# A change to a kernel

A Trainium2 kernel in raw Bass. Each change is traced through the code before it is run; then its result is given, and at the end why.

## The inputs

From the reference program:

~~~python
D_MODEL = 1024
BATCH = 1
SEQ = 512
DEPTH = 2
D_MIX = D_MODEL
D_RNN = D_MIX // 2
RNN_HEADS = 8
RNN_BLOCK = D_RNN // RNN_HEADS
CONV_WIDTH = 4
CONV_PAD = (2, 1)
LRU_C = 8.0
GLA_HEADS = 4
GLA_DV_TOTAL = D_MIX - D_RNN
GLA_DK_TOTAL = GLA_DV_TOTAL // 2
GLA_DV = GLA_DV_TOTAL // GLA_HEADS
GLA_DK = GLA_DK_TOTAL // GLA_HEADS
GLA_RANK = 16
GLA_TAU = 16.0
GLA_CHUNK = 64
D_FF = ((8 * D_MODEL + 2) // 3 + 255) // 256 * 256
D_IN = 2 * D_RNN + 2 * GLA_DK_TOTAL + 2 * GLA_DV_TOTAL + 2 * GLA_RANK
RMS_EPS = 1e-6
kernel_name = 'hymba_rglru_gla_encoder'
_drawn_inputs = setup_inputs
def setup_inputs(seed: int = 0) -> dict:
    key = jax.random.key(seed)
    ks = jax.random.split(key, 24)
    L = DEPTH
    def nrm(k, shape, scale):
        return jax.random.normal(k, shape, jnp.float32) * scale
    def gain(k, shape):
        return 1.0 + nrm(k, shape, 0.02)
    u = jax.random.uniform(ks[10], (L, 2, D_RNN), jnp.float32, minval=0.9, maxval=0.999)
    a = u ** (1.0 / LRU_C)
    lam = jnp.log(a) - jnp.log1p(-a)
    return {
        'x': nrm(ks[0], (BATCH, SEQ, D_MODEL), 1.0),
        'mix_norm_pre': gain(ks[1], (L, D_MODEL)),
        'mix_norm_post': gain(ks[2], (L, D_MODEL)),
        'w_in': nrm(ks[3], (L, D_MODEL, D_IN), D_MODEL ** -0.5),
        'conv_w': nrm(ks[4], (L, CONV_WIDTH, D_RNN), CONV_WIDTH ** -0.5),
        'conv_b': nrm(ks[5], (L, D_RNN), 0.01),
        'lru_w_a': nrm(ks[6], (L, 2, RNN_HEADS, RNN_BLOCK, RNN_BLOCK), RNN_BLOCK ** -0.5),
        'lru_b_a': nrm(ks[7], (L, 2, D_RNN), 0.01),
        'lru_w_x': nrm(ks[8], (L, 2, RNN_HEADS, RNN_BLOCK, RNN_BLOCK), RNN_BLOCK ** -0.5),
        'lru_b_x': nrm(ks[9], (L, 2, D_RNN), 0.01),
        'lru_lambda': lam,
        'rnn_out_norm': gain(ks[11], (L, D_RNN)),
        'gla_w_gate': nrm(ks[12], (L, 2, GLA_RANK, GLA_DK_TOTAL), GLA_RANK ** -0.5),
        'gla_b_gate': nrm(ks[13], (L, 2, GLA_DK_TOTAL), 0.1),
        'gla_out_norm': gain(ks[14], (L, GLA_DV)),
        'w_out': nrm(ks[15], (L, D_MIX, D_MODEL), D_MIX ** -0.5),
        'ffn_norm_pre': gain(ks[16], (L, D_MODEL)),
        'ffn_norm_post': gain(ks[17], (L, D_MODEL)),
        'w_ffn_gate': nrm(ks[18], (L, D_MODEL, D_FF), D_MODEL ** -0.5),
        'w_ffn_up': nrm(ks[19], (L, D_MODEL, D_FF), D_MODEL ** -0.5),
        'w_ffn_down': nrm(ks[20], (L, D_FF, D_MODEL), D_FF ** -0.5),
    }
def setup_inputs(seed=0):
    import zlib
    import numpy as np
    out = dict(_drawn_inputs(seed))
    spreads = {}
    factors = {'lru_b_a': 28.504,
     'lru_b_x': 8.0,
     'rnn_out_norm': 8.666,
     'gla_out_norm': 14.314,
     'ffn_norm_post': 3.333}
    for name, (base, spread) in spreads.items():
        noise = np.random.default_rng([zlib.crc32(name.encode()), seed]).standard_normal(out[name].shape)
        drawn = base * np.exp(spread * noise) if base else spread * noise
        out[name] = __import__('jax').numpy.asarray(drawn.astype(out[name].dtype))
    for name, factor in factors.items():
        out[name] = (out[name] * factor).astype(out[name].dtype)
    return out
~~~

## The kernel

This version passes the check below. Parts that the changes do not touch are left out, as marked.

~~~python
from contextlib import ExitStack
import concourse.bass as bass
from concourse import mybir
ALU = mybir.AluOpType
ACT = mybir.ActivationFunctionType
F32 = mybir.dt.float32
F32R = mybir.dt.float32r
U8 = mybir.dt.uint8
BF16 = mybir.dt.bfloat16
P = 128
EPS = 1e-6
LRU_C = 8.0
TAU = 16.0
CHUNK = 64
EXP_LN = "natural_log_exp_and_others"
SILU = "silu_and_others"
class Signal:
    def __init__(self, sem, per_layer, before=0):
        self.sem, self.per_layer, self.before = sem, per_layer, before
    def after(self, layer, n):
        return layer * self.per_layer + (n + self.before)
def trunk(nc, x, mix_norm_pre, mix_norm_post, w_in, conv_w, conv_b, lru_w_a, lru_b_a, lru_w_x,
          lru_b_x, lru_lambda, rnn_out_norm, gla_w_gate, gla_b_gate, gla_out_norm, w_out,
          ffn_norm_pre, ffn_norm_post, w_ffn_gate, w_ffn_up, w_ffn_down, out):
    LAYERS, D, D_IN = w_in.shape
    SEQ = x.shape[1]
    D_FF = w_ffn_gate.shape[2]
    D_RNN = conv_w.shape[2]
    RANK, DK_ALL = gla_w_gate.shape[2:]
    DV = gla_out_norm.shape[1]
    HEADS = (D - D_RNN) // DV
    DK = DK_ALL // HEADS
    assert (x.shape[0], SEQ, D, D_RNN, DK, DV, RANK) == (1, 512, 1024, 512, 64, 128, 16)
    NC = D // P
    NS = SEQ // P
    NR = D_RNN // P
    NF = D_FF // P
    PAIRS = HEADS // 2
    NDP = 2 * PAIRS
    NCH = SEQ // CHUNK
    LAST = LAYERS - 1
# ... lines 42 to 44 left out
    XR, LR, QK, V, G, GR = 0, NR, NR + 1, NR + 5, NR + 9, NR + 13
    IN_COLS = [c * P for c in range(NR)] + [D_IN - P] + [q0 + c * P for c in range(4)] \
        + [v0 + c * P for c in range(HEADS)] + [g0 + c * P for c in range(HEADS)] \
        + [D_RNN + c * P for c in range(NR)]
    B_OUT = len(IN_COLS)
    B_FF = B_OUT + NC
    B_DOWN = B_FF + 2 * NF
    DOWN_UNITS = [8, 8, NF - 16]
    NB = B_DOWN + 3 * NC
    RAW, SPL = 2, 4
    GAP = SPL - 1
    assert B_OUT % SPL == 1 and NC % SPL == 0 and (2 * NF) % SPL == 0 and (3 * NC) % SPL == 0
    def slot(b, ring):
        return (b if b < B_OUT else b + GAP) % ring
    def loads_before(b):
        return sum(slot(a, RAW) == slot(b, RAW) for a in range(b))
    LOADS = [sum(slot(a, RAW) == s for a in range(NB)) for s in range(RAW)]
    def free_after(b, ring):
        return b if b == B_OUT else b - ring + 1
    rows = {}
    n_rows = 0
# ... lines 66 to 70 left out
    COL_TANH = n_rows
    COL_EXP = n_rows + 2 * NR
    n_cols = n_rows + 4 * NR
    ctx = ExitStack()
    with ctx:
        def sb(name, shape, dt=F32, stack=ctx):
            return stack.enter_context(nc.sbuf_tensor(name, shape, dt))
        def sem(name):
            return ctx.enter_context(nc.semaphore(name))
        def signal(name, per_layer, before=0):
            return Signal(sem(name), per_layer, before)
        xT = sb("xT", [P, NC, SEQ])
        h_hi = sb("h_hi", [P, NC, SEQ], F32R)
        h_lo = sb("h_lo", [P, NC, SEQ], F32R)
        raw = sb("raw", [P, RAW, 8 * P])
        w_hi = sb("w_hi", [P, SPL, 8 * P], F32R)
        w_lo = sb("w_lo", [P, SPL, 8 * P], F32R)
        sq = sb("sq", [P, 2, SEQ])
        y32 = sb("y32", [P, 2, SEQ])
# ... lines 90 to 96 left out
        ones = sb("ones", [P, P])
        mask = sb("mask", [P, 2, P], U8)
        pcol = sb("pcol", [P, LAYERS, n_cols])
        par = sb("par", [P, n_cols])
# ... lines 101 to 108 left out
        def at(first, n):
            return mix[:, first:first + n, :]
        x_r = at(0, 4)
        rnn_r, rnn_i, rnn_t = at(0, 8), at(8, 8), at(16, 8)
# ... lines 113 to 123 left out
        kdec = at(40, 4)
        kdT = kdec.rearrange("p k (t d) -> p k t d", t=NS)
        v = at(44, 4)
        lru_w = at(44, 4).rearrange("p t s -> p (t s)").rearrange(
            "p (g r t j) -> p g r t j", g=2, r=2, t=NR)
        sg = at(48, 4)
        xs = at(0, 8).rearrange("p t s -> p (t s)").rearrange("p (t d) -> p t d", t=NS)
        mask32 = mix[:, 8, 0:2 * P].rearrange("p (d i) -> p d i", d=2)
        prow = mix[0:n_rows, 9, 0:LAYERS * P].rearrange("r (l p) -> r l p", l=LAYERS)
        sp = mix[:, 10, 0:8 * LAYERS * 2 * NR].rearrange("p (n l k) -> p n l k", n=8, l=LAYERS)
        bank = [ctx.enter_context(nc.psum_tensor(f"bank{i}", [P, SEQ], F32)) for i in range(8)]
        X_BANKS = [4, 5]
        FIRST = [0, 1, 2, 3]
        IN_BANKS = FIRST + [4, 5] + (B_OUT - 6) * [0, 1]
        LRU_BANKS = [2, 3, 4, 5]
        T_BANKS = [6, 2, 3, 4]
        U_BANKS = [[2, 3], [4, 5]]
        S_BANKS = [[0, 1], [2, 3]]
        O_BANKS = [6, 4, 5, 0]
        OUT_BANKS = [2, 3, 4, 5]
        DOWN_BANKS = [4, 5]
        STAT = 7
        loaded = [Signal(sem(f"loaded{s}"), 16 * LOADS[s]) for s in range(RAW)]
        hi_made = signal("hi_made", NB)
        lo_made = signal("lo_made", NB, RAW)
        block_used = signal("block_used", NB, SPL)
        s_gain, s_par, s_out = sem("s_gain"), sem("s_par"), sem("s_out")
        s_x = [sem(f"s_x{n}") for n in range(NC // 2)]
        lru_loaded, gla_loaded = signal("lru_loaded", 4 * 16), signal("gla_loaded", 2 * 16)
        const_made, masks_made = sem("const_made"), sem("masks_made")
        gain_turned, par_turned, pcol_made, gain_made, sp_step, sp_exp = (
            sem(n) for n in ("gain_turned", "par_turned", "pcol_made", "gain_made", "sp_step", "sp_exp"))
        x_turned, y_turned, x_odd, y_even, y_odd = (
            sem(n) for n in ("x_turned", "y_turned", "x_odd", "y_even", "y_odd"))
        par_made, lru_zeroed, scores_zeroed = signal("par_made", 2), signal("lru_zeroed", 2), signal("scores_zeroed", 1)
        x_made = signal("x_made", 2 * NC, NC)
        SQ_RNN, SQ_HEAD, SQ_POST, SQ_POST1, N_SQ = 0, 4, 8, 16, 24
        sq_made = signal("sq_made", N_SQ)
        xsq_made, xacc_made = signal("xsq_made", 2 * NC, NC), signal("xacc_made", 2 * (NC - 1), NC - 1)
        ST_HEAD, ST_POST, ST_PRE1, ST_POST1, N_ST = 2, 6, 8, 9, 11
        stat_mm = signal("stat_mm", N_ST)
        stat_read, rstd_made = signal("stat_read", 9, 1), signal("rstd_made", 9)
        H_Y, H_X1, H_X2 = 0, NC, 2 * NC
# ... lines 167 to 171 left out
        ghi_made, glo_made = signal("ghi_made", NF), signal("glo_made", NF)
        conv_step, in_made = signal("conv_step", 4 * NR), signal("in_made", B_OUT)
        lru_mm, lru_sig, tanh_made = signal("lru_mm", 16), signal("lru_sig", 16), signal("tanh_made", 8)
        z_mm, z_abs, z_min, z_exp, z_log = (
# ... lines 176 to 191 left out
        score_mm, score_kept, o_mm = signal("score_mm", 8), signal("score_kept", 8), signal("o_mm", HEADS)
        def chunk_of(d, j):
            return j if d == 0 else NCH - 1 - j
        block = ctx.enter_context(nc.Block())
        @block.sync
        def _(sp_eng):
            def load_block(l, b, s, src, units=8):
                gap = free_after(b, RAW) if isinstance(b, int) else b + (1 - RAW)
                sp_eng.wait_ge(lo_made.sem, lo_made.after(l, gap))
                sp_eng.dma_start(raw[:, s, 0:units * P].rearrange("p (k c) -> p k c", k=units),
                                 src).then_inc(loaded[s].sem, 16)
            def cols(w, l, c):
                return w[l, :, bass.ds(c, P)].rearrange("(k p) c -> p k c", p=P)
            def first_block(l, layer, b):
                load_block(l, b, slot(b, RAW), cols(w_in, layer, IN_COLS[b]))
            def load_x(n):
                part = slice(n * 2 * P, (n + 1) * 2 * P)
                sp_eng.dma_start(xs[:, :, part], x[0, :, part].rearrange("(t p) d -> p t d", p=P)) \
                    .then_inc(s_x[n], 16)
# ... lines 211 to 215 left out
            load_x(NC // 2 - 1)
            for b in range(RAW + 1, SPL):
                first_block(0, 0, b)
            for name, src in (("mix_post", mix_norm_post),
# ... lines 220 to 262 left out
            for half in range(2):
                for t in range(NS):
                    sp_eng.wait_ge(y_odd if t % 2 else y_even, half * NS // 2 + t // 2 + 1)
                    sp_eng.dma_start(out[0, t * P:(t + 1) * P, half * 512:(half + 1) * 512],
                                     xs[:, t, half * 512:(half + 1) * 512]).then_inc(s_out, 16)
            sp_eng.wait_ge(s_out, 16 * 2 * NS)
        @block.gpsimd
        def _(pool):
# ... lines 271 to 287 left out
            def rest(l, b, b_slot, s, units=8):
                pool.wait_ge(hi_made.sem, hi_made.after(l, b + 1))
                pool.wait_ge(block_used.sem, block_used.after(l, b_slot))
                pool.tensor_tensor(w_lo[:, s, 0:units * P], raw[:, s % RAW, 0:units * P],
                                   w_hi[:, s, 0:units * P].bitcast(F32), ALU.subtract).then_inc(lo_made.sem, 1)
            def rest_of(l, b, units=8):
                rest(l, b, free_after(b, SPL), slot(b, SPL), units)
            def sum_squares(l, n_sq, n_acc):
                for c in range(1, NC):
                    pool.wait_ge(xsq_made.sem, xsq_made.after(l, n_sq + c + 1))
                    if c > 1:
                        pool.wait_ge(xacc_made.sem, xacc_made.after(l, n_acc + c - 1))
                    pool.tensor_tensor(y32[:, 0, :], sq[:, 0, :] if c == 1 else y32[:, 0, :], sq[:, c % 2, :],
                                       ALU.add).then_inc(xacc_made.sem, 1)
            def first_blocks(l):
                for b in range(SPL):
                    rest_of(l, b)
# ... lines 305 to 341 left out
        def _(act):
            def head(l, b, s, n_loads, gap, units=8):
                ring = loaded[s % RAW]
                act.wait_ge(ring.sem, ring.after(l, n_loads * 16 + 16))
                act.wait_ge(block_used.sem, block_used.after(l, gap))
                act.activation(w_hi[:, s, 0:units * P], raw[:, s % RAW, 0:units * P],
                               ACT.Copy).then_inc(hi_made.sem, 1)
            def head_of(l, b, units=8):
                head(l, b, slot(b, SPL), loads_before(b), free_after(b, SPL), units)
            def inverse_rms(l, n, mms, features, dst=rstd):
                act.wait_ge(stat_mm.sem, stat_mm.after(l, mms))
                act.activation(dst[:], bank[STAT][:], ACT.Ln, bias=EPS, scale=1.0 / features) \
                    .then_inc(stat_read.sem, 1)
                act.wait_ge(stat_read.sem, stat_read.after(l, n + 1))
                act.activation(dst[:], dst[:], ACT.Exp, scale=-0.5).then_inc(rstd_made.sem, 1)
            def split_x(l, c, n_x, gain):
                act.wait_ge(x_made.sem, x_made.after(l, n_x + c + 1))
                act.activation(h_hi[:, c, :], xT[:, c, :], ACT.Copy, scale=gain).then_inc(y_hi.sem, 1)
            def square_x(l, c, n_acc):
                if c >= 2:
                    act.wait_ge(xacc_made.sem, xacc_made.after(l, n_acc + max(1, c - 2)))
                act.activation(sq[:, c % 2, :], xT[:, c, :], ACT.Square).then_inc(xsq_made.sem, 1)
            def split_and_square_x(l, n_x, n_acc, gain):
                for c in range(NC):
                    split_x(l, c, n_x, gain(c))
                    square_x(l, c, n_acc)
            def split_hi(l, c, n):
                act.wait_ge(y32_made.sem, y32_made.after(l, n + 1))
                act.activation(h_hi[:, c, :], y32[:, c % 2, :], ACT.Copy).then_inc(y_hi.sem, 1)
            def square_of_output(l, c, n_m, n_acc):
                act.wait_ge(m_made.sem, m_made.after(l, n_m + c + 1))
                if c >= 2:
                    act.wait_ge(acc_made.sem, acc_made.after(l, n_acc + c - 1))
                act.activation(sq[:, c % 2, :], m[:, c, :], ACT.Square).then_inc(sq_made.sem, 1)
            def square_of_last(l, psum, n_acc):
                act.wait_ge(block_used.sem, block_used.after(l, NB if n_acc else B_FF))
                act.wait_ge(acc_made.sem, acc_made.after(l, n_acc + NC - 2))
                act.activation(sq[:, (NC - 1) % 2, :], bank[psum][:], ACT.Square) \
                    .then_inc(sq_made.sem, 1)
# ... lines 381 to 398 left out
            with act.Fori(0, LAYERS) as l:
# ... lines 400 to 451 left out
                act.activation(sg, sg, ACT.Silu).then_inc(sgate_made.sem, 1)
                act.wait_ge(in_made.sem, in_made.after(l, B_OUT))
                act.activation(gate_r, gate_r, ACT.Gelu_apprx_tanh).then_inc(gelu_made.sem, 1)
                head_of(l, B_OUT)
                head_of(l, B_OUT + 1)
                act.preload_act_table_set(EXP_LN)
                act.wait_ge(yrnn_made.sem, yrnn_made.after(l, 1))
# ... lines 459 to 462 left out
                inverse_rms(l, 1, ST_HEAD, D_RNN)
                head_of(l, B_OUT + 2)
                head_of(l, B_OUT + 3)
                def square_of_head(h):
                    act.wait_ge(o_mm.sem, o_mm.after(l, h + 1))
                    act.activation(sq[:, h % 2, :], bank[O_BANKS[h]][:], ACT.Square).then_inc(sq_made.sem, 1)
                square_of_head(0)
                square_of_head(1)
                for c in range(NR):
                    split_hi(l, c, c)
                for h in range(HEADS):
                    if h:
                        act.wait_ge(head_scaled.sem, head_scaled.after(l, h))
                    else:
                        act.wait_ge(y32_made.sem, y32_made.after(l, NR))
                    inverse_rms(l, 2 + h, ST_HEAD + h + 1, DV)
                    if h:
                        split_hi(l, NR + h - 1, NR + h - 1)
                    if h + 2 < HEADS:
                        square_of_head(h + 2)
                split_hi(l, NC - 1, NC - 1)
                for c in range(NC):
                    head_of(l, B_OUT + c + SPL)
                    square_of_output(l, c, 0, 0) if c < NC - 1 else square_of_last(l, OUT_BANKS[c % len(OUT_BANKS)], 0)
                inverse_rms(l, 6, ST_POST + 2, D)
                split_and_square_x(l, 0, 0, lambda c: par[:, rows["ffn_pre"] + c:rows["ffn_pre"] + c + 1])
                inverse_rms(l, 7, ST_PRE1 + 1, D, rstd_h)
                act.preload_act_table_set(SILU)
                with act.Fori(0, NF // 2) as i:
                    for j in range(2):
                        f = i * 2 + j
                        b = i * 4 + (B_FF + SPL + 2 * j)
                        loads = [i * 2 + loads_before(B_FF + SPL + 2 * j + n) for n in range(2)]
                        head(l, b, 2 * j, loads[0], b + (1 - SPL))
                        act.wait_ge(gate_scaled.sem, gate_scaled.after(l, f + 1))
                        act.activation(sq[:, j, :], sq[:, j, :], ACT.Silu).then_inc(silu_made.sem, 1)
                        head(l, b + 1, 2 * j + 1, loads[1], b + (2 - SPL))
                        act.wait_ge(g32_made.sem, g32_made.after(l, f + 1))
                        act.activation(g_hi[:, bass.ds(f, 1), :], y32[:, j:j + 1, :], ACT.Copy) \
                            .then_inc(ghi_made.sem, 1)
                for b in range(B_DOWN + SPL, NB):
                    head_of(l, b, DOWN_UNITS[(b - B_DOWN) % 3])
                    c, n = divmod(b - SPL - B_DOWN, 3)
                    if n == 2:
                        square_of_output(l, c, NC, NC - 1)
                act.preload_act_table_set(EXP_LN)
                with act.If(l < LAYERS - 1):
                    head_of(l + 1, 0)
                square_of_output(l, NC - 2, NC, NC - 1)
                with act.If(l < LAYERS - 1):
                    head_of(l + 1, 1)
                    head_of(l + 1, 2)
                square_of_last(l, DOWN_BANKS[(NC - 1) % 2], NC - 1)
                with act.If(l < LAYERS - 1):
                    head_of(l + 1, 3)
# ... lines 518 to 520 left out
            for half in range(2):
                act.wait_ge(y_turned, half + 1)
                for t in range(1, NS, 2):
                    act.activation(xs[:, t, half * 512:(half + 1) * 512], bank[NS * half + t][:], ACT.Copy) \
                        .then_inc(y_odd, 1)
        @block.tensor
        def _(pe):
            def keep_warm(n):
                for _ in range(n):
                    pe.matmul(bank[6][:, 0:P], ones[:], ones[:], start=True, stop=True)
            def passes(psum, s, unit, a_hi, a_lo, first, last):
                hi, lo = (w[:, s, unit * P:(unit + 1) * P] for w in (w_hi, w_lo))
                pe.matmul(psum, hi, a_hi, start=first, stop=False)
                pe.matmul(psum, hi, a_lo, start=False, stop=False)
                return pe.matmul(psum, lo, a_hi, start=False, stop=last)
            def project(l, b, s, psum, n_h=None):
                pe.wait_ge(lo_made.sem, lo_made.after(l, b + 1))
                if n_h is not None:
                    pe.wait_ge(y_lo.sem, y_lo.after(l, n_h))
                for k in range(NC):
                    last = passes(bank[psum][:], s, k, h_hi[:, k, :], h_lo[:, k, :], k == 0, k == NC - 1)
                last.then_inc(block_used.sem, 1)
            def project_first(l, b, n_h, n_acc, n_read):
                early = NC - 2
                for k in range(early):
                    pe.wait_ge(y_lo.sem, y_lo.after(l, n_h + k + 1))
                    for n in range(SPL):
                        if k == 0:
                            pe.wait_ge(lo_made.sem, lo_made.after(l, b + n + 1))
                        passes(bank[FIRST[n]][:], n, k, h_hi[:, k, :], h_lo[:, k, :], k == 0, False)
                stat(l, n_read, y32[:, 0, :], xacc_made.sem, xacc_made.after(l, n_acc), True, True)
                pe.wait_ge(y_lo.sem, y_lo.after(l, n_h + NC))
                for n in range(SPL):
                    for k in range(early, NC):
                        last = passes(bank[FIRST[n]][:], n, k, h_hi[:, k, :], h_lo[:, k, :], False, k == NC - 1)
                    last.then_inc(block_used.sem, 1)
            WARM = 22
            def stat(l, n_read, src, wait_sem, wait_value, first, last):
                if first:
                    pe.wait_ge(stat_read.sem, stat_read.after(l, n_read))
                pe.wait_ge(wait_sem, wait_value)
                pe.matmul(bank[STAT][:], ones[:], src, start=first, stop=last).then_inc(stat_mm.sem, 1)
            def turn4(dst, srcs, size=P):
                for i, src in enumerate(srcs):
                    last = pe.transpose(dst[:, i * P:(i + 1) * P], src, ident[:])
                return last
            pe.wait_ge(const_made, 1)
            pe.matmul(bank[6][:, 0:P], ones[:], ones[:], start=True, stop=True).then_inc(block_used.sem, SPL)
            pe.matmul(bank[6][:, 0:P], ones[:], ones[:], start=True, stop=True).then_inc(z_mm.sem, z_mm.before)
            pe.wait_ge(const_made, 6)
# ... lines 571 to 586 left out
            with pe.Fori(0, LAYERS) as l:
                def project_in(b):
                    if b >= 6:
                        before = max(a for a in range(b) if IN_BANKS[a] == IN_BANKS[b])
                        pe.wait_ge(in_made.sem, in_made.after(l, before + 1))
                    project(l, b, slot(b, SPL), IN_BANKS[b])
                project_first(l, XR, -NC, 0, 0)
                for b in range(LR, V):
# ... lines 595 to 614 left out
                pe.wait_ge(z_abs.sem, z_abs.after(l, NDP))
                for t in range(NS):
                    turn4(bank[T_BANKS[t]], [vT[:, c, t * P:(t + 1) * P] for c in range(HEADS)]) \
                        .then_inc(v_turned.sem, 1)
                for b in range(G, GR):
                    project_in(b)
                def turn_k_dec(k):
                    pe.wait_ge(kdec_made.sem, kdec_made.after(l, k + 1))
                    turn4(bank[T_BANKS[k]], [kdec[:, k, t * P:(t + 1) * P] for t in range(NS)]) \
                        .then_inc(kd_turned.sem, 1)
                def chunk_products(k):
                    d, pair = divmod(k, PAIRS)
                    if k == 0:
                        pe.wait_ge(kd_made.sem, kd_made.after(l, NDP))
                    if k >= 2:
                        pe.wait_ge(state_made.sem, state_made.after(l, (k - 1) * (NCH - 1)))
                    if k != 1:
                        pe.matmul(bank[6][:, 0:1], ones[:], ones[:, 0:1], start=True, stop=True)
                    for j in range(NCH - 1):
                        t, half = divmod(chunk_of(d, j), 2)
                        p0, c0 = CHUNK * half, j // 2 * DV
                        for odd in range(2):
                            last = pe.matmul(bank[U_BANKS[k % 2][j % 2]][DK * odd:DK * odd + DK, c0:c0 + DV],
                                             kdT[p0:p0 + CHUNK, k, t, DK * odd:DK * odd + DK],
                                             v[p0:p0 + CHUNK, t, (2 * pair + odd) * DV:(2 * pair + odd + 1) * DV],
                                             start=True, stop=True)
                    last.then_inc(u_mm.sem, 1)
                def score(h):
                    pair, odd = divmod(h, 2)
                    if h >= 2:
                        pe.wait_ge(score_kept.sem, score_kept.after(l, 2 * (h - 1)))
                    for d in range(2):
                        for t in range(NS):
                            a, b = (z[DK * odd:DK * odd + DK, d * PAIRS + pair, t * P:(t + 1) * P] for z in (ke, qe))
                            last = pe.matmul(bank[S_BANKS[odd][d]][:, t * P:(t + 1) * P], a, b, start=True, stop=True)
                        last.then_inc(score_mm.sem, 1)
                def output(h):
                    pair, odd = divmod(h, 2)
                    dst = bank[O_BANKS[h]]
                    pe.wait_ge(score_kept.sem, score_kept.after(l, 2 * h + 2))
                    for d in range(2):
                        for t in range(NS):
                            pe.matmul(dst[:, t * P:(t + 1) * P], v[:, t, h * DV:(h + 1) * DV],
                                      scores[:, 2 * d + h % 2, t * P:(t + 1) * P],
                                      start=(d == 0 and t == 0), stop=False, skip_group_check=True)
                    for d in range(2):
                        for j in range(NCH - 1):
                            i0 = chunk_of(d, j + 1) * CHUNK
                            last = pe.matmul(dst[:, i0:i0 + CHUNK],
                                             states[DK * odd:DK * odd + DK, d * PAIRS + pair, j, :],
                                             qe[DK * odd:DK * odd + DK, d * PAIRS + pair, i0:i0 + CHUNK],
                                             start=False, stop=(d == 1 and j == NCH - 2), skip_group_check=True)
                    last.then_inc(o_mm.sem, 1)
                def head_stat(h):
                    stat(l, 2 + h, sq[:, h % 2, :], sq_made.sem, sq_made.after(l, SQ_HEAD + h + 1), True, True)
                def project_out(b, ks):
                    for k in ks:
                        pe.wait_ge(y_lo.sem, y_lo.after(l, H_Y + k + 1))
                        last = passes(bank[OUT_BANKS[(b - B_OUT) % len(OUT_BANKS)]][:], slot(b, SPL), k, h_hi[:, k, :], h_lo[:, k, :],
                                      k == 0, k == NC - 1)
                    if k == NC - 1:
                        last.then_inc(block_used.sem, 1)
                pe.wait_ge(v_made.sem, v_made.after(l, NS))
                for k in range(NDP - 1):
                    turn_k_dec(k)
                project_in(GR)
                turn_k_dec(NDP - 1)
                project_in(GR + 1)
                chunk_products(0)
                project_in(GR + 2)
                chunk_products(1)
                project_in(GR + 3)
                chunk_products(2)
                pe.wait_ge(in_made.sem, in_made.after(l, B_OUT))
                score(0)
                chunk_products(3)
                pe.wait_ge(state_made.sem, state_made.after(l, 3 * (NCH - 1)))
                score(1)
                output(0)
                score(2)
                pe.wait_ge(state_made.sem, state_made.after(l, state_made.per_layer))
                output(1)
                stat(l, 1, y32[:, 0, :], yacc_made.sem, yacc_made.after(l, NR - 1), True, True)
                score(3)
                output(2)
                head_stat(0)
                head_stat(1)
                output(3)
                head_stat(2)
                for c in range(3):
                    pe.wait_ge(lo_made.sem, lo_made.after(l, B_OUT + c + 1))
                    if c == 2:
                        pe.wait_ge(head_scaled.sem, head_scaled.after(l, 2))
                    project_out(B_OUT + c, range(NR))
                    if c == 1:
                        head_stat(3)
                for c in range(3):
                    project_out(B_OUT + c, range(NR, NC))
                for b in range(B_OUT + 3, B_FF):
                    if b >= B_OUT + len(OUT_BANKS):
                        pe.wait_ge(m_made.sem, m_made.after(l, b - B_OUT - len(OUT_BANKS) + 1))
                    pe.wait_ge(lo_made.sem, lo_made.after(l, b + 1))
                    project_out(b, range(NC))
                stat(l, 6, y32[:, 0, :], acc_made.sem, acc_made.after(l, NC - 1), True, False)
                stat(l, 6, sq[:, (NC - 1) % 2, :], sq_made.sem, sq_made.after(l, SQ_POST + NC), False, True)
                keep_warm(WARM)
                project_first(l, B_FF, H_X1, NC - 1, 7)
                with pe.Fori(1, NF // 2) as i:
# ... lines 723 to 727 left out
                with pe.Fori(0, NC // 4) as i:
                    for j in range(4):
# ... lines 730 to 732 left out
                        for n, units in enumerate(DOWN_UNITS):
                            pe.wait_ge(lo_made.sem, lo_made.after(l, i * 12 + (B_DOWN + 3 * j + n + 1)))
                            pe.wait_ge(glo_made.sem, glo_made.after(l, k + units - (n == 2)))
                            for u in range(units):
                                if k == NF - 1:
                                    pe.wait_ge(glo_made.sem, glo_made.after(l, NF))
                                last = passes(bank[psum][:], (3 * j + n) % SPL, u, g_hi[:, k, :], g_lo[:, k, :],
                                              k == 0, k == NF - 1)
                                k += 1
                            last.then_inc(block_used.sem, 1)
                stat(l, 8, y32[:, 0, :], acc_made.sem, acc_made.after(l, 2 * (NC - 1)), True, False)
                stat(l, 8, sq[:, (NC - 1) % 2, :], sq_made.sem, sq_made.after(l, SQ_POST1 + NC), False, True)
                keep_warm(WARM)
            for c in range(NC):
                half, i = divmod(c, NC // 2)
                if c % 2:
                    pe.wait_ge(x_odd, c // 2 + 1)
                else:
                    pe.wait_ge(x_made.sem, x_made.after(LAST, NC + c // 2 + 1))
                for t in range(NS):
                    last = pe.transpose(bank[NS * half + t][:, i * P:(i + 1) * P], xT[:, c, t * P:(t + 1) * P], ident[:])
                if i == NC // 2 - 1:
                    last.then_inc(y_turned, 1)
        @block.vector
        def _(dve):
            def rest_of_x(l, c, n, gain):
                dve.wait_ge(y_hi.sem, y_hi.after(l, n + c + 1))
                dve.scalar_tensor_tensor(h_lo[:, c, :], xT[:, c, :], gain, h_hi[:, c, :].bitcast(F32),
                                         ALU.mult, ALU.subtract).then_inc(y_lo.sem, 1)
            dve.memset(carrier[:, 0:1], 0.0).then_inc(m_made.sem, 2)
            dve.memset(carrier[:, 2:3], 0.0).then_inc(z_min.sem, 1)
            dve.wait_ge(const_made, 11)
            dve.tensor_copy(mask[:], mask32).then_inc(masks_made, 1)
            dve.wait_ge(gain_turned, 1)
            dve.tensor_copy(pre_gain[:, 0:LAYERS, :],
# ... lines 768 to 779 left out
            def step(ins):
                done[0] += 1
                ins.then_inc(sp_step, 1)
                dve.wait_ge(sp_step, done[0])
            lam = pcol[:, :, rows["lam"]:rows["lam"] + 2 * NR]
            dve.wait_ge(sp_exp, 2)
            step(dve.tensor_scalar(sp[:, 2], sp[:, 1], 2.0, None, ALU.add))
            step(dve.reciprocal(sp[:, 3], sp[:, 2]))
            step(dve.tensor_tensor(sp[:, 4], sp[:, 1], sp[:, 3], ALU.mult))
            step(dve.tensor_tensor(sp[:, 5], sp[:, 4], sp[:, 4], ALU.mult))
            step(dve.tensor_scalar(sp[:, 6], sp[:, 5], 1.0 / 19, None, ALU.mult))
            for odd in range(17, 1, -2):
                step(dve.scalar_tensor_tensor(sp[:, 6], sp[:, 6], 1.0 / odd, sp[:, 5], ALU.add, ALU.mult))
            step(dve.scalar_tensor_tensor(sp[:, 6], sp[:, 6], 1.0, sp[:, 4], ALU.add, ALU.mult))
            step(dve.tensor_scalar(sp[:, 7], lam, -1.0, 0.0, ALU.mult, ALU.max))
            step(dve.scalar_tensor_tensor(sp[:, 7], sp[:, 6], 2.0, sp[:, 7], ALU.mult, ALU.add))
            dve.tensor_scalar(pcol[:, :, COL_TANH:COL_TANH + 2 * NR], sp[:, 7], LRU_C / 2, None,
                              ALU.mult).then_inc(pcol_made, 1)
            dve.tensor_scalar(pcol[:, :, COL_EXP:COL_EXP + 2 * NR], sp[:, 7], -LRU_C, None,
                              ALU.mult).then_inc(pcol_made, 1)
            dve.wait_ge(pcol_made, LAYERS + 2)
            def col(name, k=0):
                k += rows[name]
                return par[:, k:k + 1]
            def split_lo(l, c, n):
                dve.wait_ge(y_hi.sem, y_hi.after(l, n + 1))
                dve.tensor_tensor(h_lo[:, c, :], y32[:, c % 2, :], h_hi[:, c, :].bitcast(F32),
                                  ALU.subtract).then_inc(y_lo.sem, 1)
            def normalise(l, n, chunks, src, gain, n_rstd):
                dve.wait_ge(rstd_made.sem, rstd_made.after(l, n_rstd + 1))
                for c in range(chunks):
                    if c >= 2:
                        dve.wait_ge(y_lo.sem, y_lo.after(l, n + c - 1))
                    dve.scalar_tensor_tensor(y32[:, c % 2, :], src[:, c, :], col(gain, c), rstd[:],
                                             ALU.mult, ALU.mult).then_inc(y32_made.sem, 1)
                    if c:
                        split_lo(l, c - 1, n + c - 1)
                split_lo(l, chunks - 1, n + chunks - 1)
            def take_output(l, c, b, psum, n, n_sq):
                dve.wait_ge(block_used.sem, block_used.after(l, b + 1))
                if c == NC - 1:
                    dve.wait_ge(sq_made.sem, sq_made.after(l, n_sq + NC))
                dve.tensor_copy(m[:, c, :], bank[psum][:]).then_inc(m_made.sem, 1)
                if c == NC - 1:
                    return
                dve.wait_ge(sq_made.sem, sq_made.after(l, n_sq + c + 1))
                if c == 0:
                    dve.tensor_copy(y32[:, 0, :], sq[:, 0, :]).then_inc(acc_made.sem, 1)
                else:
                    dve.wait_ge(acc_made.sem, acc_made.after(l, n + c))
                    dve.tensor_tensor(y32[:, 0, :], y32[:, 0, :], sq[:, c % 2, :], ALU.add).then_inc(acc_made.sem, 1)
            def scale_branch(c, gain):
                dve.scalar_tensor_tensor(m[:, c, :], m[:, c, :], col(gain, c), rstd[:], ALU.mult, ALU.mult) \
                    .then_inc(m_scaled.sem, 1)
            def add_to_x(l, c, n):
                dve.wait_ge(m_scaled.sem, m_scaled.after(l, n + c + 1))
                dve.tensor_tensor(xT[:, c, :], xT[:, c, :], m[:, c, :], ALU.add).then_inc(x_made.sem, 1)
            def add_branch(l, n, gain, n_rstd, n_h, h_gain):
                dve.wait_ge(rstd_made.sem, rstd_made.after(l, n_rstd + 1))
                dve.wait_ge(m_made.sem, m_made.after(l, n + NC))
                for c in range(NC + 1):
                    if c < NC:
                        scale_branch(c, gain)
                        add_to_x(l, c, n)
                    if c:
                        rest_of_x(l, c - 1, n_h, h_gain(c - 1))
            with dve.Fori(0, LAYERS) as l:
# ... lines 847 to 853 left out
                def take_in(b, dst):
                    rows_ = slice(96, P) if b == LR else slice(0, P)
                    dve.wait_ge(block_used.sem, block_used.after(l, b + 1))
                    dve.tensor_tensor(dst, bank[IN_BANKS[b]][rows_, :], rstd_h[rows_, :],
                                      ALU.mult).then_inc(in_made.sem, 1)
# ... lines 859 to 884 left out
                for k in range(NDP):
                    dve.wait_ge(la_made.sem, la_made.after(l, k + 1))
                    seq = kdec[:, k, :] if k < PAIRS else kdec[:, k, ::-1]
                    dve.tensor_tensor_scan(seq, reset[:], seq, 0.0, ALU.mult, ALU.add).then_inc(b_made.sem, 1)
                    if k == 0:
                        take_in(V + 1, vT[:, 1, :])
                take_in(V + 2, vT[:, 2, :])
                def group(z, d):
                    return z[:, d * NR:(d + 1) * NR, :]
                for d in range(2):
                    dve.wait_ge(r_exp.sem, r_exp.after(l, NR * (d + 1)))
# ... lines 896 to 898 left out
                    dve.tensor_scalar(r, r, -1.0, 1.0, ALU.mult, ALU.add).then_inc(rnn_a.sem, 1)
                    take_in(V + 3, vT[:, 3, :]) if d == 0 else take_in(G, sg[:, 0, :])
                for t in range(NS):
                    dve.wait_ge(v_turned.sem, v_turned.after(l, t + 1))
                    dve.tensor_copy(v[:, t, :], bank[T_BANKS[t]][:]).then_inc(v_made.sem, 1)
                def beta(d):
                    r, t = group(rnn_r, d), group(rnn_t, d)
                    dve.wait_ge(root_made.sem, root_made.after(l, d + 1))
                    dve.wait_ge(rnn_a.sem, rnn_a.after(l, d + 1))
                    dve.scalar_tensor_tensor(t, r, 1.0, t, ALU.add, ALU.mult).then_inc(rnn_beta.sem, 1)
                for k in range(NDP):
                    d, pair = divmod(k, PAIRS)
                    dve.wait_ge(eb_made.sem, eb_made.after(l, k + 1))
                    dve.wait_ge(enb_made.sem, enb_made.after(l, k + 1))
                    last = 0 if d else CHUNK - 1
                    dve.tensor_copy(decay[:, k, :], qe[:, k, :].rearrange("p (n t) -> p n t", t=CHUNK)[:, :, last]) \
                        .then_inc(decay_made.sem, 1)
# ... lines 916 to 921 left out
                    dve.tensor_tensor(chunks[0], chunks[1],
                                      decay[:, k, :].rearrange("p (n o) -> p n o", o=1).to_broadcast([P, NCH, CHUNK]),
                                      ALU.mult).then_inc(kdec_made.sem, 1)
                    if k < 3:
                        take_in(G + 1 + k, sg[:, 1 + k, :])
                    if k == 2:
                        beta(0)
                def make_states(k):
                    dve.wait_ge(u_mm.sem, u_mm.after(l, k + 1))
                    for j in range(NCH - 1):
                        u = bank[U_BANKS[k % 2][j % 2]][:, j // 2 * DV:(j // 2 + 1) * DV]
                        c = chunk_of(k // PAIRS, j)
                        if j == 0:
                            last = dve.tensor_copy(states[:, k, j, :], u)
                        else:
                            dve.wait_ge(state_made.sem, state_made.after(l, k * (NCH - 1) + j))
                            last = dve.scalar_tensor_tensor(states[:, k, j, :], states[:, k, j - 1, :],
                                                            decay[:, k, c:c + 1], u, ALU.mult, ALU.add)
                        last.then_inc(state_made.sem, 1)
                def keep(h):
                    if h >= 2:
                        dve.wait_ge(o_mm.sem, o_mm.after(l, h - 1))
                    for d in range(2):
                        dve.wait_ge(score_mm.sem, score_mm.after(l, 2 * h + d + 1))
                        dve.tensor_copy(carrier[:, 2 * h + d:2 * h + d + 1], ones[:, 0:1])
                        dve.copy_predicated(scores[:, 2 * d + h % 2, :].rearrange("p (t i) -> p t i", t=NS),
                                            mask[:, d:d + 1, :].to_broadcast([P, NS, P]), bank[S_BANKS[h % 2][d]][:].rearrange("p (t i) -> p t i", t=NS)) \
                            .then_inc(score_kept.sem, 1)
                def scans(d):
                    dve.wait_ge(rnn_u[d].sem, rnn_u[d].after(l, 1))
                    for c in range(NR):
                        a, u = (z[:, d * NR + c, :] if d == 0 else z[:, d * NR + c, ::-1] for z in (rnn_r, rnn_i))
                        dve.tensor_tensor_scan(u, a, u, 0.0, ALU.mult, ALU.add).then_inc(scan_made.sem, 1)
                def take_k_dec(k):
                    dve.wait_ge(kd_turned.sem, kd_turned.after(l, k + 1))
                    dve.tensor_copy(kdT[:, k], bank[T_BANKS[k]][:].rearrange("p (t d) -> p t d", t=NS)) \
                        .then_inc(kd_made.sem, 1)
                for k in range(NDP - 1):
                    take_k_dec(k)
                beta(1)
                take_in(GR, gate_r[:, 0, :])
                take_k_dec(NDP - 1)
                dve.wait_ge(rnn_beta.sem, rnn_beta.after(l, 2))
                dve.wait_ge(rnn_xi.sem, rnn_xi.after(l, 2))
                dve.tensor_tensor(group(rnn_i, 1), group(rnn_i, 1), group(rnn_t, 1), ALU.mult) \
                    .then_inc(rnn_u[1].sem, 1)
                scans(0)
                take_in(GR + 1, gate_r[:, 1, :])
# ... lines 970 to 980 left out
                make_states(3)
                keep(1)
                dve.wait_ge(hsum_made.sem, hsum_made.after(l, 1))
                dve.wait_ge(gelu_made.sem, gelu_made.after(l, 1))
                dve.tensor_tensor(y_rnn, group(rnn_i, 0), gate_r, ALU.mult).then_inc(yrnn_made.sem, 1)
                dve.wait_ge(block_used.sem, block_used.after(l, B_OUT))
                keep(2)
                keep(3)
                normalise(l, H_Y, NR, y_rnn, "rnn_norm", 1)
                dve.wait_ge(sgate_made.sem, sgate_made.after(l, 1))
                for h in range(HEADS):
                    n = H_Y + NR + h
                    dve.wait_ge(rstd_made.sem, rstd_made.after(l, 3 + h))
                    dve.wait_ge(y_lo.sem, y_lo.after(l, n - 1))
                    dve.scalar_tensor_tensor(y32[:, h % 2, :], bank[O_BANKS[h]][:], col("gla_norm"), rstd[:],
                                             ALU.mult, ALU.mult).then_inc(head_scaled.sem, 1)
                    dve.wait_ge(head_scaled.sem, head_scaled.after(l, h + 1))
                    dve.tensor_tensor(y32[:, h % 2, :], y32[:, h % 2, :], sg[:, h, :], ALU.mult) \
                        .then_inc(y32_made.sem, 1)
                    split_lo(l, NR + h, n)
                for c in range(NC):
                    take_output(l, c, B_OUT + c, OUT_BANKS[c % len(OUT_BANKS)], 0, SQ_POST)
                add_branch(l, 0, "mix_post", 6, H_X1, lambda c: col("ffn_pre", c))
                with dve.Fori(0, NF // 2) as i:
                    dve.wait_ge(rstd_made.sem, rstd_made.after(l, 8))
                    for j in range(2):
                        f = i * 2 + j
                        b = i * 4 + (B_FF + 2 * j)
                        dve.wait_ge(block_used.sem, block_used.after(l, b + 1))
                        dve.tensor_tensor(sq[:, j, :], bank[2 * j][:], rstd_h[:], ALU.mult) \
                            .then_inc(gate_scaled.sem, 1)
                        dve.wait_ge(block_used.sem, block_used.after(l, b + 2))
                        dve.tensor_tensor(y32[:, j, :], bank[2 * j + 1][:], rstd_h[:], ALU.mult) \
                            .then_inc(up_scaled.sem, 1)
                        dve.wait_ge(silu_made.sem, silu_made.after(l, f + 1))
                        dve.wait_ge(up_scaled.sem, up_scaled.after(l, f + 1))
                        dve.tensor_tensor(y32[:, j, :], sq[:, j, :], y32[:, j, :], ALU.mult) \
                            .then_inc(g32_made.sem, 1)
                        dve.wait_ge(ghi_made.sem, ghi_made.after(l, f + 1))
                        dve.tensor_tensor(g_lo[:, bass.ds(f, 1), :], y32[:, j:j + 1, :],
                                          g_hi[:, bass.ds(f, 1), :].bitcast(F32), ALU.subtract) \
                            .then_inc(glo_made.sem, 1)
                dve.wait_ge(glo_made.sem, glo_made.after(l, NF))
                for c in range(NC):
                    take_output(l, c, B_DOWN + 3 * c + 2, DOWN_BANKS[c % 2], NC - 1, SQ_POST1)
                with dve.If(l < LAYERS - 1):
                    add_branch(l, NC, "ffn_post", 8, H_X2, lambda c: next_gain[:, c:c + 1])
# ... lines 1028 to 1033 left out
            for half in range(2):
                dve.wait_ge(y_turned, half + 1)
                for t in range(0, NS, 2):
                    dve.tensor_copy(xs[:, t, half * 512:(half + 1) * 512], bank[NS * half + t][:]).then_inc(y_even, 1)
_INS = ['x', 'mix_norm_pre', 'mix_norm_post', 'w_in', 'conv_w', 'conv_b', 'lru_w_a', 'lru_b_a', 'lru_w_x',
        'lru_b_x', 'lru_lambda', 'rnn_out_norm', 'gla_w_gate', 'gla_b_gate', 'gla_out_norm', 'w_out',
        'ffn_norm_pre', 'ffn_norm_post', 'w_ffn_gate', 'w_ffn_up', 'w_ffn_down']
def kernel(**inputs):
# ... lines 1042 to 1046 left out
    for name in _INS:
        a = np.ascontiguousarray(inputs[name])
        arrays[f"in_{name}"] = a
        args.append(nc.dram_tensor(f"in_{name}", a.shape, mybir.dt.from_np(a.dtype), kind="ExternalInput").ap())
    shape = arrays["in_x"].shape
    args.append(nc.dram_tensor("out_x", shape, F32, kind="ExternalOutput").ap())
    trunk(nc, *args)
    r = run_bass_kernel_spmd(nc, [arrays], core_ids=[0])
    return r.results[0]["out_x"]
~~~

## The check

Each version is built for the chip and then run in the instruction-level simulator with its race detector on. The run must end, and the outputs must be finite and agree with the reference within bounds. A version can fail by a data race, a semaphore race, a deadlock, NaN or inf, wrong values, a read of memory that it has not written, or a refusal by the build. The simulator fills memory that was never written with NaN and refuses most reads of bytes that still belong to an earlier tile. The race detector takes semaphore waits and drains, with what follows from them, as order. Queue order serves between TensorE's matmuls and transposes, except in the row-tile case below; on another engine it does not order a compute instruction's write after an earlier compute instruction's read, whatever the distance. It also counts as data races, when nothing orders them, two engines on one PSUM bank and 32-partition quadrant, reads included; two matmuls from different row tiles of one tiling mode into one bank and quadrant; and two Pool instructions in which different Q7 cores both read or both write the same 16 partitions, the cores being counted from each operand's start partition. A wait on an engine's compute instruction covers its earlier compute instructions. Most reads of SBUF or PSUM bytes last written under another tensor's name are refused, padding included.

## Change 1, to the kernel above

~~~diff
--- before.py
+++ after.py
@@ -690,13 +690,17 @@
                 chunk_products(3)
                 pe.wait_ge(state_made.sem, state_made.after(l, 3 * (NCH - 1)))
                 score(1)
+                keep_warm(4)
                 output(0)
+                keep_warm(4)
                 score(2)
                 pe.wait_ge(state_made.sem, state_made.after(l, state_made.per_layer))
                 output(1)
+                keep_warm(4)
                 stat(l, 1, y32[:, 0, :], yacc_made.sem, yacc_made.after(l, NR - 1), True, True)
                 score(3)
                 output(2)
+                keep_warm(4)
                 head_stat(0)
                 head_stat(1)
                 output(3)
~~~

### Trace

1. The diff, in order, all on the TensorE queue in the layer loop:
 - Hunk line 1: `keep_warm(4)` between `score(1)` and `output(0)`.
 - Hunk line 2: `keep_warm(4)` between `output(0)` and `score(2)`.
 - Hunk line 3: `keep_warm(4)` between `output(1)` and `stat(l, 1, ...)`.
 - Hunk line 4: `keep_warm(4)` between `output(2)` and `head_stat(0)`.
 Each call issues four `pe.matmul(bank[6][:, 0:P], ones[:], ones[:], start=True, stop=True)`. They write bank 6, columns 0..127, all four quadrants. No semaphore, shape or allocation changes.

2. Operand legality. `ones` is an F32 SBUF tile [128, 128], and the output is 128 fp32 columns inside one PSUM bank. The same helper already runs from `keep_warm(WARM)`. `ones` is used in earlier statistics after the `const_made` waits, so it is written. Nothing for the build to refuse.

3. Who uses bank 6 here? `O_BANKS = [6, 4, 5, 0]`, so `output(0)` accumulates head 0 in bank 6, all 512 columns. `T_BANKS[0]` is also 6, with VectorE copies for `v` and `kdT[:, 0]`. `chunk_products` for k = 0, 2, 3 writes `bank[6][:, 0:1]`.

4. First call, before `output(0)`. Could it collide with the VectorE read of `kdT[:, 0]`? `chunk_products(0)` waits `kd_made.after(l, NDP)`, that is, all four copies, earlier on the same queue. The read is closed. `output(0)` then begins with `start=(d == 0 and t == 0)`, which clears the written bits of the whole bank on its quadrants, so the ones-products are overwritten. TensorE writes land in issue order, as the Trainium skill's PSUM page states. This call is harmless.

5. Second call, after `output(0)`. Bank 6 now holds head 0. The first added matmul has `start=True`, so columns 0..127 are overwritten by 128.0 (sum of 128 ones times ones). Is head 0 already consumed? Its readers are ScalarE's `square_of_head(0)` on `bank[O_BANKS[h]][:]` and VectorE's `scalar_tensor_tensor(y32[:, h % 2, :], bank[O_BANKS[h]][:], ...)`. Both come later in their engines' programs, so head 0 loses its first 128 sequence positions. That alone is a value fault.

6. Is the second call also unordered against a reader? `square_of_head(0)` waits `o_mm.after(l, 1)`, incremented by the last matmul of `output(0)`, ahead of the added call. Taken alone that leaves a race. However, ScalarE runs `inverse_rms(l, 1, ST_HEAD, D_RNN)` first, which waits `stat_mm.after(l, 2)`. The layer's first increment comes from `project_first`, the second from `stat(l, 1, ...)`, which is issued after calls two and three. A wait on an engine's compute instruction covers its earlier compute instructions, so calls two and three precede the ScalarE read. The suspicion of a race in step 5's call closes; the overwrite remains.

7. Fourth call, after `output(2)` and before `head_stat(0)`. It is issued after `stat(l, 1)`, so the `stat_mm` wait of 2 does not cover it. Does TensorE wait for ScalarE's read before it? Between `stat(l, 1)` and the call, the waits are `score(3)`: `score_kept.after(l, 4)`, and `output(2)`: `score_kept.after(l, 6)`. Count 6 is `keep(2)` on VectorE, which waits `block_used` B_OUT, `o_mm` 1 and `score_mm` 5 and 6. None depends on `square_of_head(0)`, which can only start after `stat(l, 1)`. The first wait that does is `head_stat(0)`'s `sq_made.after(l, SQ_HEAD + 1)`, issued after the four matmuls.

8. So ScalarE reads all of bank 6 while TensorE may write columns 0..127 of the same bank, with no chain either way. The PSUM page says such a pair on one bank and quadrant raises a collision. It occurs in layer 0 and again in layer 1. Lines 459–462 and 970–980 are left out, but the former sit on ScalarE before its read and the latter on VectorE before `keep(1)`, so they cannot make TensorE wait for that read.

9. The VectorE read of head 0 waits `rstd_made.after(l, 3)`, which follows `head_stat(0)`, issued after the fourth call; that pair is ordered. The later heads use banks 4, 5 and 0, which no added line touches. No wait was added, so no deadlock arises.

10. Weighing: head 0's overwritten columns give finite wrong values on every schedule, visible only at the final comparison. The unordered pair of step 7 exists on every schedule and is met by the race detector during layer 0, before any output is compared. The forecast is a data race on bank 6 between the fourth `keep_warm(4)` and `square_of_head(0)`.

Verdict before the run: it fails with a data race (chance of passing: 2 in 100).

### Result

The version failed with a data race.

~~~text
PsumBankConflict: PSUM bank conflict (core 0): PE WRITE(bank6) and the earlier Activation READ(bank6) both use PSUM bank 6, partitions 0-31, and nothing orders them: the earlier instruction is Activation instruction #107 and engine PE is only synchronized with Activation instructions through #102.
Prior Instruction I-1512 : ACT Activation wait:S[o_mm]>=R[Activation_tmp_1404] out=[dt.float32@sq_set:[[1024, 128], [1, 512]]] in=[dt.float32@bank6_set:[[512, 128], [1, 512]], 0, 1, 0] func=ActivationFunctionType.Square  update:S[sq_made]++1
Current Instruction I-3190 :  PE Matmult out=[dt.float32@bank6_set:[[512, 128], [1, 128]]] in=[dt.float32@ones_set:[[128, 128], [1, 128]], dt.float32@ones_set:[[128, 128], [1, 128]]] start_tensor_calc=True stop_tensor_calc=True tile_size=(128, 128) tile_position=(0, 0) 
~~~

## Trying a fix

Steps 5 and 7 found it: PE I-3190 is a `keep_warm(4)` write after `output(2)`; Activation I-1512, #107, is `square_of_head(0)`, while PE is synchronized only through #102. Calls two to four need consumed banks: after `output(h)`, `S_BANKS[h % 2]` is already covered by its `score_kept` wait.

~~~diff
--- before.py
+++ after.py
@@ -526,7 +526,7 @@
         @block.tensor
         def _(pe):
-            def keep_warm(n):
+            def keep_warm(n, psum=6):
                 for _ in range(n):
-                    pe.matmul(bank[6][:, 0:P], ones[:], ones[:], start=True, stop=True)
+                    pe.matmul(bank[psum][:, 0:P], ones[:], ones[:], start=True, stop=True)
             def passes(psum, s, unit, a_hi, a_lo, first, last):
                 hi, lo = (w[:, s, unit * P:(unit + 1) * P] for w in (w_hi, w_lo))
@@ -693,13 +693,13 @@
                 keep_warm(4)
                 output(0)
-                keep_warm(4)
+                keep_warm(4, S_BANKS[0][1])
                 score(2)
                 pe.wait_ge(state_made.sem, state_made.after(l, state_made.per_layer))
                 output(1)
-                keep_warm(4)
+                keep_warm(4, S_BANKS[1][1])
                 stat(l, 1, y32[:, 0, :], yacc_made.sem, yacc_made.after(l, NR - 1), True, True)
                 score(3)
                 output(2)
-                keep_warm(4)
+                keep_warm(4, S_BANKS[0][1])
                 head_stat(0)
                 head_stat(1)
~~~

The calls after `output(0)`, `output(1)` and `output(2)` now write banks 1, 3 and 1, following `score_kept` waits of 2, 4 and 6 that cover `keep(0)`, `keep(1)` and `keep(2)`. Bank 6 keeps head 0. The next `score(2)`, `score(3)` and `project_first` products overwrite the dummy data with `start=True`. No count or allocation changes. Row tiles in the reused banks are the small remaining risk: the added matmuls use the full array, a mix that `output` already has. Chance of passing: 95 in 100.

The patched version passed the check.

The pass confirms the cause and the patch on the checked schedule; the patched version was not run on a chip. The patch cures both the unordered pair and the overwrite of head 0. It keeps all four calls where the change put them, adds no wait and gives up no overlap. The three moved calls were tested together, so no run shows that each one needed its own move. The first call rightly stays in bank 6.

## Why change 1 failed

Two engines that use one PSUM bank and quadrant with nothing ordering them are a fault, by the message and by the PSUM page of the Trainium skill. Before the change, TensorE's next write to bank 6 after `output(0)` was `keep_warm(WARM)`, issued behind `head_stat(0)` and the `y_lo` waits of `project_out`, so both readers of head 0 had finished.

A chip is harmed: where the two accesses meet in time the PSUM page gives a collision error with wrong data, and on any timing the second to fourth calls overwrite head 0's first 128 columns with `start=True` before VectorE uses them (values not run).

The trace in hindsight. Step 7 decided it, with step 6 clearing the second and third calls of a race. Step 8 partly rested on left-out lines, and the results do not contradict its argument about them. The overwrite of head 0 in step 5 is a second fault, masked by the stop. The patched version lacks it too, since no added call after `output(0)` writes bank 6.

To carry over. When dummy matmuls are added to keep the array busy, check whether their scratch bank holds a live result at that point in the queue, and whether the waits put every read or write of that bank and quadrant by another engine before or after them.
